# A change to a kernel

A Trainium2 kernel in Tile for eight cores. Each change is traced through the code before it is run; then its result is given, and at the end why.

## The inputs

From the reference program:

~~~python
D_MODEL = 1024
BATCH = 1
SEQ = 512
DEPTH = 2
GRID_W = 64
CTX_LEN = 256
EPS = 1e-6
N_MOD = 6
POOL_GROUPS = 4
POOL_GDIM = D_MODEL // 16
POOL_DIM = POOL_GROUPS * POOL_GDIM
POOL_WINDOWS = (2, 4, 8, 16)
SSD_HEADS = 4
SSD_HEAD_DIM = 64
SSD_INNER = SSD_HEADS * SSD_HEAD_DIM
SSD_GROUPS = 2
SSD_STATE = 64
SSD_CONV = 5
SSD_CHUNK = 128
SSD_DIRS = 2
SSD_XBC = SSD_INNER + 2 * SSD_GROUPS * SSD_STATE
SSD_PROJ = SSD_INNER + SSD_XBC + SSD_DIRS * SSD_HEADS
ATTN_HEADS = 4
ATTN_KV_HEADS = 2
HEAD_DIM = 128
ATTN_REP = ATTN_HEADS // ATTN_KV_HEADS
ATTN_DIM = ATTN_HEADS * HEAD_DIM
KV_DIM = ATTN_KV_HEADS * HEAD_DIM
ATTN_PROJ = ATTN_DIM + 2 * KV_DIM
Q_BLOCK = 128
ROPE_THETA = 10000.0
D_MIX = POOL_DIM + SSD_INNER + ATTN_DIM
D_IN = POOL_DIM + SSD_PROJ + ATTN_PROJ
D_FF = -(-(8 * D_MODEL) // (3 * 256)) * 256
kernel_name = 'hybrid_pool_ssd_gqa_dit_block'
_drawn_inputs = setup_float32
def setup_float32(seed: int = 0) -> dict:
    key = jax.random.key(0)
    ks = jax.random.split(key, 24)
    f32 = jnp.float32
    def nrm(k, shape, scale):
        return jax.random.normal(k, shape, f32) * scale
    dt0 = jnp.exp(jax.random.uniform(ks[13], (DEPTH, SSD_DIRS, SSD_HEADS), f32, math.log(1e-3), math.log(1e-1)))
    return {
        'x': nrm(ks[0], (BATCH, SEQ, D_MODEL), 1.0),
        'c': nrm(ks[1], (BATCH, D_MODEL), 1.0),
        'ctx': nrm(ks[2], (BATCH, CTX_LEN, D_MODEL), 1.0),
        'c_ctx': nrm(ks[3], (D_MODEL,), 1.0),
        'norm1_w': 1.0 + nrm(ks[4], (DEPTH, D_MODEL), 0.05),
        'norm2_w': 1.0 + nrm(ks[5], (DEPTH, D_MODEL), 0.05),
        'w_mod': nrm(ks[6], (DEPTH, D_MODEL, N_MOD * D_MODEL), 0.5 * D_MODEL ** -0.5),
        'b_mod': nrm(ks[7], (DEPTH, N_MOD * D_MODEL), 0.02),
        'w_in': nrm(ks[8], (DEPTH, D_MODEL, D_IN), D_MODEL ** -0.5),
        'pool_w': nrm(ks[9], (DEPTH, POOL_GROUPS, POOL_GDIM, POOL_GDIM), POOL_GDIM ** -0.5),
        'pool_scale': 1.0 + nrm(ks[10], (DEPTH, POOL_DIM), 0.1),
        'conv_w': nrm(ks[11], (DEPTH, SSD_CONV, SSD_XBC), SSD_CONV ** -0.5),
        'conv_b': nrm(ks[12], (DEPTH, SSD_XBC), 0.02),
        'dt_bias': dt0 + jnp.log(-jnp.expm1(-dt0)),
        'a_log': jnp.log(jax.random.uniform(ks[14], (DEPTH, SSD_DIRS, SSD_HEADS), f32, 1.0, 16.0)),
        'd_skip': 1.0 + nrm(ks[15], (DEPTH, SSD_DIRS, SSD_HEADS), 0.1),
        'ssd_norm_w': 1.0 + nrm(ks[16], (DEPTH, SSD_INNER), 0.05),
        'q_norm_w': 1.0 + nrm(ks[17], (DEPTH, HEAD_DIM), 0.05),
        'k_norm_w': 1.0 + nrm(ks[18], (DEPTH, HEAD_DIM), 0.05),
        'w_out': nrm(ks[19], (DEPTH, D_MIX, D_MODEL), D_MIX ** -0.5),
        'w1': nrm(ks[20], (DEPTH, D_MODEL, D_FF), D_MODEL ** -0.5),
        'w3': nrm(ks[21], (DEPTH, D_MODEL, D_FF), D_MODEL ** -0.5),
        'w2': nrm(ks[22], (DEPTH, D_FF, D_MODEL), D_FF ** -0.5),
    }
def setup_float32(seed=0):
    import zlib
    import numpy as np
    out = dict(_drawn_inputs(seed))
    spreads = {}
    factors = {'ctx': 4.852,
     'norm1_w': 3.055,
     'pool_scale': 2.761,
     'conv_b': 8.0,
     'd_skip': 8.0,
     'ssd_norm_w': 5.096,
     'q_norm_w': 8.0,
     'k_norm_w': 8.0}
    for name, (base, spread) in spreads.items():
        noise = np.random.default_rng([zlib.crc32(name.encode()), seed]).standard_normal(out[name].shape)
        drawn = base * np.exp(spread * noise) if base else spread * noise
        out[name] = jnp.asarray(drawn.astype(out[name].dtype))
    for name, factor in factors.items():
        out[name] = (out[name] * factor).astype(out[name].dtype)
    return out
def setup_inputs():
    return {k: jnp.asarray(v).astype(jnp.bfloat16) for k, v in setup_float32(0).items()}
~~~

## The kernel

This version passes the check below. Parts that the changes do not touch are left out, as marked.

~~~python
import numpy as np
import ml_dtypes
import concourse.bass as bass
from concourse import mybir
BF = mybir.dt.bfloat16
F32 = mybir.dt.float32
AF = mybir.ActivationFunctionType
OP = mybir.AluOpType
AX = mybir.AxisListType
GRP = [list(range(8))]
EPS = 1e-6
NEG = -1.0e30
# ... lines 13 to 94 left out
def kernel(tc, ins, outs):
    nc = tc.nc
    pe, dve, act, gp, sp = nc.tensor, nc.vector, nc.scalar, nc.gpsimd, nc.sync
# ... lines 98 to 103 left out
    with contextlib.ExitStack() as es:
        cpool = es.enter_context(tc.sbuf_pool(name="const", bufs=1))
        wp = es.enter_context(tc.sbuf_pool(name="weights", bufs=1))
        ap_ = es.enter_context(tc.sbuf_pool(name="acts", bufs=1))
        tp = es.enter_context(tc.sbuf_pool(name="tmp", bufs=2))
        ps = es.enter_context(tc.psum_pool(name="psum", bufs=4))
        def psS(shape, dt=F32, tag="s", bufs=4):
            return ps.tile(shape, dt, name=tag, tag=tag, bufs=bufs)
        def psB(shape, dt=F32):
            return ps.tile(shape, dt, name="b", tag="b", bufs=2)
# ... lines 114 to 134 left out
        ident = cpool.tile([128, 128], BF, name="ident")
        ones = cpool.tile([128, 128], BF, name="ones")
# ... lines 137 to 158 left out
        def wpieces(l, nm):
            dct, c0, c1 = {"wxb": (wxb, 512, 1032), "wkv": (wkv, 1544, 2056), "wq": (wq, 1032, 1544), "wpz": (wpz, 0, 512)}[nm]
# ... lines 161 to 171 left out
        for (c0, n, off) in ((0, 64, bass.ds(hs_r * 64, 64)), (64, 64, bass.ds(g_r * 64 + 256, 64)), (128, 128, slice(384, 512))):
# ... lines 173 to 260 left out
        AS = {}
        def mod_as(l, which):
            sc = mod[l][:, (1 + 3 * which) * 8:(2 + 3 * which) * 8]
            A = cpool.tile([128, 8, 2], F32, name=f"A{l}{which}")
# ... lines 265 to 271 left out
        xsT = ap_.tile([128, 8, 96], F32, name="xsT")
# ... lines 273 to 276 left out
        for q in range(2):
# ... lines 278 to 280 left out
            qs = slice(4 * q, 4 * q + 4)
# ... lines 282 to 288 left out
        wrm = cpool.tile([128, 512], BF, name="wrm")
# ... lines 290 to 294 left out
        def stats(src, n, nsplit=1, sq=None):
            if sq is None:
                sq = tp.tile([128, 8, 96], BF, name="sq")
                m = 8 // nsplit
                for q in range(nsplit):
                    act.activation(sq[:, q * m:(q + 1) * m, 0:n], src[:, q * m:(q + 1) * m], AF.Square)
            pss = psS([128, 96])
            for k in range(8):
                pe.matmul(pss[:, 0:n], onesd[:], sq[:, k, 0:n], start=(k == 0), stop=(k == 7))
            rs = tp.tile([128, 96], F32, name="rs")
            rstd(rs[:, 0:n], pss[:, 0:n], 1.0, "rsl")
            return rs
        br1 = lambda a, ci, n: a[:, :, ci].unsqueeze(2).to_broadcast([128, 8, n])
        def adaln_half(src, H, T1, h, A, S, dst, lo, pre, rs):
# ... lines 309 to 315 left out
            for ci, a0, a1 in regs:
                o = dst[:, :, a0:a1] if lo is None else t1[:, :, a0:a1]
                dve.tensor_tensor(o, t1[:, :, a0:a1], br1(S, ci, a1 - a0), OP.add)
            if lo is not None:
                act.copy(dst, t1)
                gp.tensor_tensor(lo, t1, dst, OP.subtract)
        def pre_k(src, T, T1, h, kk, A):
            ks = slice(4 * kk, 4 * kk + 4)
            H = T // 2
            for ci, a0, a1 in [(0, 0, 32)] + ([(1, 32, 48)] if H == 48 else []):
                if h is None:
                    v = lambda a: a[:, ks, 0:T].rearrange("p k (h t) -> p k h t", h=2)[:, :, :, a0:a1]
                    dve.tensor_tensor(v(T1), v(src), A[:, ks, ci].unsqueeze(2).unsqueeze(3).to_broadcast([128, 4, 2, a1 - a0]), OP.mult)
                else:
                    v = lambda a: a[:, ks, h * H + a0:h * H + a1]
                    dve.tensor_tensor(v(T1), v(src), A[:, ks, ci].unsqueeze(2).to_broadcast([128, 4, a1 - a0]), OP.mult)
        def fin_k(T1, H, h, kk, rs, S, dst):
            ks = slice(4 * kk, 4 * kk + 4)
            t1 = T1[:, ks, h * H:(h + 1) * H]
            dve.tensor_tensor(t1, t1, rs.unsqueeze(1).to_broadcast([128, 4, H]), OP.mult)
            for ci, a0, a1 in [(0, 0, 32)] + ([(1, 32, 48)] if H == 48 else []):
                dve.tensor_tensor(dst[:, ks, a0:a1], t1[:, :, a0:a1], S[:, ks, ci].unsqueeze(2).to_broadcast([128, 4, a1 - a0]), OP.add)
# ... lines 338 to 340 left out
        def layer_consts(l):
            c2 = cpool.tile([96, 2, 128], F32, name="c2", tag="c2")
            s2 = cpool.tile([96, 2, 128], F32, name="s2", tag="s2")
            cos = tf[0:96, TF_COS:TF_COS + 128]
            sin = tf[0:96, TF_SIN:TF_SIN + 128].rearrange("p (a f t) -> p a f t", a=2, f=2)
            for j in range(2):
                w = qkw[:, j, l]
                gp.tensor_tensor(c2[:, j], cos, w, OP.mult)
                for hf in range(2):
                    w_ = w.rearrange("p (a f t) -> p a f t", a=2, f=2)[:, :, 1 - hf]
                    gp.tensor_tensor(s2[:, j].rearrange("p (a f t) -> p a f t", a=2, f=2)[:, :, hf], sin[:, :, hf], w_, OP.mult)
            C6[l], S6[l] = c2, s2
        def conv_consts(l):
            pcw = psS([128, 16], BF)
            pe.transpose(pcw[:, 0:6], cwst[0:6, l, 0:128], ident[0:6, 0:6])
            pe.transpose(pcw[:, 8:14], cwst[0:6, l, 128:256], ident[0:6, 0:6])
            cwc = cpool.tile([128, 16], F32, name=f"cwc{l}")
            cwb = cpool.tile([128, 2], BF, name=f"cwb{l}")
            cbs = cpool.tile([128, 2], F32, name=f"cbs{l}")
# ... lines 360 to 363 left out
            def pe_part():
                pcb = psS([128, 1])
                pe.matmul(pcb[:], tb[:, TB_SELC:TB_SELC + 128], cwb[:, 0:1], start=True, stop=True)
                return pcb
            def dve_part(pcb):
                cwm = cpool.tile([128, 2, 5, 128], BF, name="cwm", tag="cwm")
                for k in range(5):
                    (gp if l else dve).tensor_scalar(cwm[:, 0, k], ident[:], cwc[:, k:k + 1], None, OP.mult)
                for k in range(5):
                    (gp if l else dve).tensor_scalar(cwm[:, 1, k], tb[:, TB_SELC:TB_SELC + 128], cwc[:, 8 + k:9 + k], None, OP.mult)
                cw[l], cbias[l] = cwm, cbs
                hm = tp.tile([128, 3, 8], F32, name="hm")
                dve.tensor_tensor(hm[:], hv[:, :, l * 8:(l + 1) * 8],
                                  tf[:, TF_OHB:TF_OHB + 8].unsqueeze(1).to_broadcast([128, 3, 8]), OP.mult)
                h3 = cpool.tile([128, 3], F32, name=f"h3{l}")
# ... lines 379 to 381 left out
            def act_part():
                ea = cpool.tile([128, 1], F32, name=f"ea{l}")
                act.activation(ea[:], hsel[l][:, 1:2], AF.Exp)
                ncA[l] = ea
            return pe_part, dve_part, act_part
        def fold_consts(l):
            pp = psS([128, 4], BF)
            pe.transpose(pp[:], psc[0:4, l], ident[0:4, 0:4])
            sc_ = cpool.tile([128, 4], F32, name=f"scol{l}")
            dve.tensor_copy(sc_[:], pp[:])
            psl = cpool.tile([64, 4], F32, name=f"psl{l}")
            dve.tensor_copy(psl[:], pp[0:64, :])
            scol[l] = sc_
            pscl[l] = psl
        xpad = ap_.tile([128, 2, 776], BF, name="xpad")
# ... lines 397 to 403 stand in the diff
        ysrc = ap_.tile([64, 8, 96], BF, name="ysrc")
        gp.memset(ysrc[:], 0.0)
        def table(name):
            act.preload_act_table_set(name)
        pidv = nc.vector.partition_id()
        dirv = pidv % 2
        FW, BW = (4, 5, 0, 1, 2, 3), (5, 4, 3, 2, 1, 0)
# ... lines 411 to 415 left out
        rs0 = stats(xsT[:], 96, sq=sq0)
        warm(8)
        load_wo(0)
        hi = ap_.tile([128, 8, 96], BF, name="hi")
        lo = ap_.tile([128, 8, 96], BF, name="lo")
        T1 = new_t1()
        mod_red(0, 0, 16)
        mod_as(0, 0)
        hv48 = lambda a, h: a[:, :, 48 * h:48 * h + 48]
        for l in range(2):
            last = l == 1
            A, S = AS[l, 0]
            if l == 0:
                for h in range(2):
                    adaln_half(hv48(xsT, h), 48, T1, h, A, S, None, None, True, None)
# ... lines 431 to 441 stand in the diff
                for j in range(4):
                    o = (pxx[:, 0], pxx[:, 1], pbc[:, 0], pcd[:, 0:96])[j]
                    for k in range(8):
# ... lines 445 to 461 stand in the diff
            xBr = ap_.tile([128, 8, 96], BF, name="xBr")
            Cr = ap_.tile([128, 8, 96], BF, name="Cr")
            dtr = ap_.tile([96, 8, 8], F32, name="dtr")
            with tc.collective(replica_groups=GRP, shared_outs=[xBr[:], Cr[:], dtr[:]], sems=3) as cc:
                s0, s1, s2 = cc.sems
                cc.remote_dma_broadcast_einops(xBr[:], xBs[:], remote_sem=s0, rearrange="R p S f -> S p R f")
                cc.remote_dma_broadcast_einops(Cr[:], Cs[:], remote_sem=s1, repeat="R p f -> S p R f")
                cc.remote_dma_broadcast_einops(dtr[:], dts[:], remote_sem=s2, repeat="R p f -> S p R f")
# ... lines 470 to 472 left out
            hls = (hi, lo) if HL[l] else (hi,)
            nh = len(hls)
            def proj(o, p, w, c0, c1, ks=range(8)):
                for k in ks:
                    pe.matmul(o, p[:, k], w[:, k, c0:c1], start=(k == 0 and p is hi), stop=(k == 7 and p is hls[-1]))
            sm = lambda nm, dt=F32, n=6: tp.tile([128, n], dt, name=nm, bufs=1)
            pq = psS([96, 512])
            proj(pq[:], hi, wq[l], 0, 512)
# ... lines 481 to 485 left out
            pk = psS([96, 256])
            for p in hls:
                proj(pk[:], p, wkv[l], 0, 256)
            for j, src in enumerate((xBr, Cr)):
                v = src[:].rearrange("p r (h t) -> p (r h) t", h=2)
                gp.tensor_copy(xpad[:, j, 2:514].rearrange("p (a t) -> p a t", t=32), v[:, :, 0:32])
                gp.tensor_copy(xpad[:, j, 518:774].rearrange("p (a t) -> p a t", t=16), v[:, :, 32:48])
# ... lines 493 to 500 left out
            def rope(eng, h0, n, src):
                j = 1 if h0 else 0
                r1 = tp.tile([96, n, 128], F32, name=f"r1{j}", tag=f"r{j}")
                r2 = tp.tile([96, n, 128], F32, name=f"r2{j}", tag=f"r{j}")
                eng.tensor_tensor(r1[:], src, C6[l][:, j].unsqueeze(1).to_broadcast([96, n, 128]), OP.mult)
                s5 = S6[l][:, j].rearrange("p (a f t) -> p a f t", a=2, f=2)
                for hf in range(2):
                    eng.tensor_tensor(v5(r2[:])[:, :, :, hf], v5(src)[:, :, :, 1 - hf],
                                      s5[:, :, hf].unsqueeze(1).to_broadcast([96, n, 2, 32]), OP.mult)
                yield
                eng.tensor_tensor(r1[:], r1[:], r2[:], OP.add)
                yield
                rkb = rk[:, h0:h0 + n].unsqueeze(2).to_broadcast([96, n, 128])
                if HL[l]:
                    eng.tensor_tensor(r2[:], r1[:], rkb, OP.mult)
# ... lines 516 to 518 left out
                else:
                    eng.tensor_tensor(qkh[:, h0:h0 + n], r1[:], rkb, OP.mult)
                    yield
                yield
            hold[0] = act.copy(qcp[:], pq[:].rearrange("p (h c) -> p h c", c=128))
# ... lines 524 to 528 left out
            for h in range(4):
                act.activation(sqk[:, h], qcp[:, h], AF.Square, accum_out=ssk[:, h:h + 1])
            rstd(rk[:, 0:4], ssk[:, 0:4], 1.0 / 128.0, "rql")
            act.copy(kcp[:], pk[:].rearrange("p (h c) -> p h c", c=128))
            rq = rope(dve, 0, 4, qcp[:])
            next(rq)
            pv_ = psS([96, 256])
            for k in range(8):
                pe.matmul(pv_[:], hi[:, k], wkv[l][:, k, 256:512], start=(k == 0), stop=(k == 7))
            dto = tp.tile([96, 8, 8], F32, name="dto", bufs=1)
            dtt = tp.tile([96, 8], F32, name="dtt", bufs=1)
            dve.tensor_tensor(dto[:], dtr[:], tf[0:96, TF_OHB:TF_OHB + 8].unsqueeze(1).to_broadcast([96, 8, 8]), OP.mult)
            dve.tensor_reduce(dtt[:], dto[:], axis=AX.X, op=OP.add)
            pdt = psS([128, 6])
# ... lines 543 to 551 left out
            dve.scalar_tensor_tensor(ab[:], vdt[:], -1.0, vdt[:], OP.mult, OP.max)
            act.activation(ex[:], ab[:], AF.Exp, scale=-1.0)
            act.activation(ln[:], ex[:], AF.Ln, bias=1.0)
            for h in range(2):
                act.activation(sqk[:, h], kcp[:, h], AF.Square, accum_out=ssk[:, 4 + h:5 + h])
            rstd(rk[:, 4:6], ssk[:, 4:6], 1.0 / 128.0, "rkl")
            for _ in rope(gp, 4, 2, kcp[:]):
# ... lines 559 to 561 left out
            dve.tensor_scalar(a_[:], dt_[:], ncA[l][:, 0:1], -1.0, OP.mult, OP.mult)
            def conv(j):
                pc = psB([128, 1024])
                for c0, o, n in ((0, 0, 512), (512, 516, 256)):
                    for k in range(5):
                        pe.matmul(pc[:, c0:c0 + n], cw[l][:, j, k], xpad[:, j, o + k:o + k + n], start=(k == 0), stop=(k == 4))
                return pc
            pcX = conv(0)
            pcs = psS([128, 2, 6])
            pe.matmul(pcs[:, 0], tf[:, TF_TRI:TF_TRI + 128], a_[:], start=True, stop=True)
            pe.matmul(pcs[:, 1], onesf[:], a_[:], start=True, stop=True)
            tms = ap_.tile([96, 8, 160], BF, name="tms")
            zr = tp.tile([96, 256], F32, name="zr", bufs=1)
            act.copy(tms[:, :, 0:128].rearrange("p (v r) c -> p v r c", v=2),
                     pv_[:].rearrange("p (v c) -> p v c", v=2).unsqueeze(2).to_broadcast([96, 2, 4, 128]))
# ... lines 577 to 582 left out
            dve.tensor_tensor(c18[:, :, 2], res[:], c18[:, :, 1], OP.subtract)
            dve.tensor_tensor(dd[:], pcs[:, 1], csl[:], OP.subtract)
            act.activation(Dd[:], dd[:], AF.Exp)
            act.activation(et[:], pcs[:, 1], AF.Exp)
            next(rq)
            ppz = psS([96, 512])
            for k in range(8):
                pe.matmul(ppz[:], hi[:, k], wpz[l][:, k, 0:512], start=(k == 0), stop=(k == 7))
# ... lines 591 to 598 stand in the diff
            atk = [ap_.tile([128, 8, 96], BF, name=f"atk{j}") for j in range(nh)]
            for j, src in enumerate((qkh, qkl)[0:nh]):
                pTq = psS([128, 4, 96], BF)
                for h in range(4):
                    pe.transpose(pTq[:, h], src[:, h], ident[0:96, 0:96])
                dve.tensor_copy(atq[:, :, 48 * j:48 * j + 48], pTq[:].rearrange("p h (f t) -> p (h f) t", f=2))
            for j, src in enumerate((qkh, qkl)[0:nh]):
                pTk = psS([128, 2, 96], BF)
                for h in range(2):
                    pe.transpose(pTk[:, h], src[:, 4 + h], ident[0:96, 0:96])
                (act.copy if j == 0 else dve.tensor_copy)(
                    atk[j][:].rearrange("p (v r) t -> p v r t", v=2), pTk[:].unsqueeze(2).to_broadcast([128, 2, 4, 96]))
            table("silu_and_others")
            XB = ap_.tile([128, 768], BF, name="XB")
            Cc = ap_.tile([128, 768], BF, name="Cc")
            zs = ap_.tile([96, 256], F32, name="zs")
            pcC = conv(1)
            act.activation(XB[:], pcX[:, 0:768], AF.Silu, bias=cbias[l][:, 0:1])
            act.activation(Cc[:], pcC[:, 0:768], AF.Silu, bias=cbias[l][:, 1:2])
            act.activation(zs[:], zr[:], AF.Silu)
# ... lines 619 to 623 left out
            aqr = ap_.tile([128, 8, 48 * nh], BF, name="aqr", tag="hr00")
            akr = [ap_.tile([128, 8, 96], BF, name=f"akr{j}") for j in range(nh)]
            tmr = ap_.tile([96, 8, 160], BF, name="tmr", tag="hr10")
            with tc.collective(replica_groups=GRP, shared_outs=[aqr[:], tmr[:]] + [a[:] for a in akr], sems=2 + nh) as cc:
                jobs = [(tmr, tms), (aqr, atq), (akr[0], atk[0])] + ([(akr[1], atk[1])] if nh == 2 else [])
                for sem, (o, i_) in zip(cc.sems, jobs):
                    cc.remote_dma_broadcast_einops(o[:], i_[:], remote_sem=sem, rearrange="R p S f -> S p R f")
                for sem, (o, i_) in zip(cc.sems, jobs):
                    cc.wait_inc(sem, 16, acquire=[o[:]])
            pX = psS([128, 6, 128], BF)
            for i in range(6):
                pe.transpose(pX[:, i], XB[:, i * 128:(i + 1) * 128], ident[:])
            Xp = tp.tile([128, 6, 64], BF, name="Xp", bufs=1)
            Xd = tp.tile([128, 6, 64], BF, name="Xd", bufs=1)
            Bt = tp.tile([128, 6, 64], BF, name="Bt", bufs=1)
            dve.tensor_copy(Bt[:], pX[:, :, 64:128])
            dve.tensor_tensor(Xp[:], pX[:, :, 0:64], dt_[:].unsqueeze(2).to_broadcast([128, 6, 64]), OP.mult)
            dve.tensor_tensor(Xd[:], Xp[:], Dd[:].unsqueeze(2).to_broadcast([128, 6, 64]), OP.mult)
            p3f = p3[:].rearrange("k j t -> k (j t)")
# ... lines 643 to 668 stand in the diff
            qc = ap_.tile([128, 2, 384], BF, name="qc")
            for j in range(nh):
                hold[0] = dve.tensor_copy(qc[:, j, 0:256].rearrange("p (r t) -> p r t", t=32), aqr[:, :, 48 * j:48 * j + 32])
                dve.tensor_copy(qc[:, j, 256:384].rearrange("p (r t) -> p r t", t=16), aqr[:, :, 48 * j + 32:48 * j + 48])
            if l == 0:
                load_wmod(0, 2048, 6144)
                load_w13(l, 0)
# ... lines 676 to 679 left out
            def scores(qt):
                if qt < 2:
                    qv = lambda j: qc[:, j, qt * 128:(qt + 1) * 128]
                    kv = lambda j, c: akr[j][:, 4 * c:4 * c + 4]
                    pA = psB([128, 2, 512])
                    chunks = [(c, pA[:, c, 0:384]) for c in range(2)]
                    pv = pA[:, :, 0:384]
                    Pd = P_all[:, qt].rearrange("p (c r) t -> p c (r t)", c=2)
                else:
                    qv = lambda j: qc[:, j, 256:384]
                    kv = lambda j, c: akr[j][:].rearrange("p r (h t) -> p r h t", h=2)[:, :, :, 32:48]
                    pA = psS([128, 256])
                    chunks = [(0, pA[:])]
                    pv = pA[:].rearrange("p (a t) -> p a t", t=16)
                    Pd = P_all[:, 2].rearrange("p r (h t) -> p (r h) t", h=2)[:, :, 32:48]
                for c, o in chunks:
                    pe.matmul(o, qv(0), kv(0, c), start=True, stop=(nh == 1))
                    if nh == 2:
                        pe.matmul(o, qv(0), kv(1, c), start=False, stop=False)
                        pe.matmul(o, qv(1), kv(0, c), start=False, stop=True)
                sco[qt] = (pv, Pd)
            mxs, rss, dgs = {}, {}, {}
            def smax(qt):
                mx = tp.tile([128, 1], F32, name=f"mx{qt}", bufs=1)
                dve.tensor_reduce(mx[:], sco[qt][0], axis=AX.XY, op=OP.max)
                nm = tp.tile([128, 1], F32, name=f"nm{qt}", bufs=1)
                i = dve.tensor_scalar(nm[:], mx[:], -sc, None, OP.mult)
                mxs[qt] = nm
                return i
            def sexp(qt):
                pv, Pd = sco[qt]
                rss[qt] = tp.tile([128, 1], F32, name=f"rs{qt}", bufs=1)
                act.activation(Pd, pv, AF.Exp, scale=sc, bias=mxs[qt][:, 0:1], accum_out=rss[qt][:])
            def sdiag(qt):
                rr = tp.tile([128, 1], F32, name=f"rr{qt}", bufs=1)
                dve.reciprocal(rr[:], rss[qt][:])
                dg = tp.tile([128, 128], BF, name=f"dg{qt}", bufs=1)
                dve.tensor_scalar(dg[:], ident[:], rr[:, 0:1], None, OP.mult)
                dgs[qt] = dg
            def transp(qt, engs):
                for q4 in range(2):
                    pTt = psS([96, 4, 128])
                    for r in range(4):
# ... lines 723 to 731 stand in the diff
                                         Pst[64:128, bass.ds(b0, 1)].rearrange("p o c -> p (o c)"),
                                         et[64:128, bass.ds(b0, 1)],
                                         pst[64:128, bass.ds(b0, 1)].rearrange("p o c -> p (o c)"), OP.mult, OP.add)
            smax(0)
            sexp(0)
            scores(1)
            Pb = tp.tile([128, 6, 64], BF, name="Pb", bufs=1)
            dve.tensor_copy(Pb[64:128], Pst[64:128])
            M = tp.tile([128, 768], BF, name="M", tag="sq")
            dve.tensor_tensor(M[:, 0:512], pSs[0][:], E[:, 0:512], OP.mult)
            smax(1)
            sexp(1)
            dve.tensor_tensor(M[:, 512:768], pSs[1][:], E[:, 512:768], OP.mult)
            sdiag(0)
            pys = [psS([64, 512]), psS([64, 256])]
            for i in range(4 if last else 6):
# ... lines 748 to 758 stand in the diff
            u = tmr[:, :, 128:160]
            pe.matmul(pP[:], pm(0), u, start=True, stop=False)
            pe.matmul(pP[:, 1:8], pm(1), u[:, 0:7], start=False, stop=False)
            pe.matmul(pP[:, 0:7], pm(2), u[:, 1:8], start=False, stop=False)
            pe.matmul(pP[:, 0:1], pm(3), u[:, 0:1], start=False, stop=False)
            pe.matmul(pP[:, 7:8], pm(4), u[:, 7:8], start=False, stop=True)
            pls = ap_.tile([96, 8, 32], BF, name="pls")
            act.copy(pls[:], pP[:])
            if not last:
                scores(2)
            yv = ysrc[:].rearrange("p r (h t) -> p (r h) t", h=2)
            dve.scalar_tensor_tensor(yv[:, :, 0:32], XB[0:64, 0:512].rearrange("p (a t) -> p a t", t=32),
                                     hsel[l][0:64, 2:3], pys[0][:].rearrange("p (a t) -> p a t", t=32), OP.mult, OP.add)
            if not last:
                dve.scalar_tensor_tensor(yv[:, :, 32:48], XB[0:64, 512:768].rearrange("p (a t) -> p a t", t=16),
                                         hsel[l][0:64, 2:3], pys[1][:].rearrange("p (a t) -> p a t", t=16),
                                         OP.mult, OP.add)
            ysr = ap_.tile([64, 8, 96], BF, name="ysr")
            plr = ap_.tile([96, 8, 32], BF, name="plr")
            if l == 0:
                mod_mm(0, 16, 48, "0b")
                mb = cpool.tile([128, 8, 64], F32, name="modr", tag="modr")
            with tc.collective(replica_groups=GRP, shared_outs=[ysr[:], plr[:]] + ([mb[:]] if l == 0 else []), sems=3 - l) as cc:
                s1, s2 = cc.sems[0:2]
                cc.remote_dma_broadcast_einops(plr[:], pls[:], remote_sem=s2, rearrange="R p S f -> S p R f")
                cc.remote_dma_broadcast_einops(ysr[:], ysrc[:], remote_sem=s1, rearrange="R p S f -> S p R f")
                if l == 0:
                    cc.remote_dma_broadcast_einops(mb[:], modp[0, 16][:].rearrange("p a b -> p (a b)"), remote_sem=cc.sems[2],
                                                   repeat="R p f -> S p R f")
                    modp[0, 16] = mb
                cc.wait_inc(s1, 16, acquire=[ysr[:]])
# ... lines 790 to 796 stand in the diff
            sdiag(1)
            if l == 0:
                load_wmod(1, 0, 6144)
                hold[0] = None
            pv(0)
            transp(1, "ad")
            if not last:
                sdiag(2)
                pv(1)
                transp(2, "ad")
            pg = psS([96, 4, 64])
# ... lines 808 to 818 stand in the diff
                act.activation(gq[:, 128 * g:128 * g + 128], gt[:, 128 * g:128 * g + 128], AF.Square,
                               accum_out=gs[:, g:g + 1])
            pooled = ap_.tile([64, 4, 96], BF, name="pooled")
            act.copy(pooled[:], pp_[:])
            if l == 0:
                mod_red(0, 16, 48)
                mod_as(0, 1)
            gr = tp.tile([96, 2], F32, name="gr", bufs=1)
            rstd(gr[:], gs[:], 1.0 / 128.0, "grl")
            stg = ap_.tile([96, 4, 64], BF, name="stg")
# ... lines 829 to 840 stand in the diff
                                               rearrange="R p S f -> S p R f")
                cc.wait_inc(cc.sems[0], 16, acquire=[aor[:]])
            T = 64 if last else 96
            ppw = psS([64, 4, 96])
            for j in range(4):
                pe.matmul(ppw[:, j], pwst[:, l, j], pooled[:, j], start=True, stop=True)
            pmx = psS([128, 4, 96], BF)
            for j in range(4):
                pe.transpose(pmx[64:128, j], stg[:, j], ident[0:96, 0:96])
            mx8 = ap_.tile([128, 4, 96], BF, name="mx8")
            for p0, src, scl in ((0, ppw[:], pscl[l][:]), (64, pmx[64:128], scol[l][64:128])):
                if last:
                    dve.tensor_tensor(mx8[p0:p0 + 64, :, 0:64].rearrange("p j (h t) -> p j h t", h=2),
                                      src.rearrange("p j (h t) -> p j h t", h=2)[:, :, :, 0:32],
                                      scl.unsqueeze(2).unsqueeze(3).to_broadcast([64, 4, 2, 32]), OP.mult)
                else:
                    dve.tensor_tensor(mx8[p0:p0 + 64], src, scl.unsqueeze(2).to_broadcast([64, 4, 96]), OP.mult)
            pmo = [psS([128, 2, T]) for _ in range(4)]
            pof = lambda d: pmo[d // 2][:, d % 2]
            g1 = mod[l][:, 16:24]
            if last:
                xs1 = ap_.tile([128, 8, 64], F32, name="xs1")
                cur = xs1
            else:
                cur = xsT
            A2, S2 = AS[l, 1]
            T1 = new_t1()
            h2 = ap_.tile([128, 2, 8, 48], BF, name="h2")
# ... lines 869 to 872 left out
            for d in range(8):
# ... lines 874 to 876 left out
                if d % 2:
# ... lines 878 to 880 left out
                    for ci, a0, a1 in ((0, 0, 32), (1, 32, 48))[0:1 if last else 2]:
                        dve.tensor_tensor(v(tg[:, :, 0:T], a0, a1), v(pmo[q][:], a0, a1),
                                          g1[:, 2 * q:2 * q + 2, ci].unsqueeze(2).unsqueeze(3).to_broadcast([128, 2, 2, a1 - a0]), OP.mult)
                    xo_ = xsT[:, 2 * q:2 * q + 2]
                    eng = dve if q == 3 else gp
                    if last:
# ... lines 887 to 889 left out
            H = T // 2
            for kk in range(2):
                pre_k(cur, T, T1, None, kk, A2)
            rs2 = stats(cur[:], T, 4)
            table("silu_and_others")
            for h in range(2):
                for kk in range(2):
                    fin_k(T1, H, h, kk, rs2[:, h * H:(h + 1) * H], S2, h2[:, h])
            NP = 8 * nt
            g2 = mod[l][:, 40:48]
            hrs = [[ap_.tile([128, 8, 4, nt], BF, name="hr", tag=f"hr{h}{kk}") for kk in range(2)] for h in range(2)]
            with tc.collective(replica_groups=GRP, shared_outs=[t[:] for hh in hrs for t in hh], sems=4) as cc:
                for i in range(4):
                    cc.remote_dma_broadcast_einops(hrs[i // 2][i % 2][:], h2[:, i // 2, 4 * (i % 2):4 * (i % 2) + 4, 0:nt],
                                                   remote_sem=cc.sems[i], repeat="R p k f -> S p R k f")
# ... lines 905 to 911 left out
            def ffn_up(half, hook=None):
                hr = hrs[half]
                G = tp.tile([128, 3, 384], BF, name="G", bufs=2)
# ... lines 915 to 922 left out
                def glu(f):
                    fn = fns[f]
                    p1, p3 = pp13[f, 0], pp13[f, 1]
# ... lines 926 to 951 left out
            def ffn_down(half, G, hook=None):
                ys = ap_.tile([128, 2, 8, 4, nt], BF, name="ys", tag=f"u{half}")
                for d in range(8):
                    pY = psS([128, 384])
                    for f in range(3):
                        fn = 128 if f < 2 else 96
                        pe.matmul(pY[:, 0:NP], w2[l][0:fn, f, d * 128:(d + 1) * 128], G[0:fn, f, 0:NP],
                                  start=(f == 0), stop=(f == 2))
                    dst = ys[:, d // 4, :, d % 4]
                    src = pY[:, 0:NP].rearrange("p (r t) -> p r t", t=nt)
                    if last:
                        if d % 2:
                            act.activation(dst, src, AF.Copy, scale=g2[:, d, 0:1])
                        else:
                            dve.tensor_scalar(dst, src, g2[:, d, 0:1], None, OP.mult)
                    else:
                        (act.copy if d % 2 else dve.tensor_copy)(dst, src)
                    if hook:
                        hook(d)
                return ys
            def new_yr(half):
                yrs[half] = [ap_.tile([128, 8, 4 * nt], BF, name="yr", tag=f"hr{half}{c}") for c in range(2)]
                return [t[:] for t in yrs[half]]
            def rs_send(cc, sems, half, ys):
                for c in range(2):
                    cc.remote_dma_broadcast_einops(yrs[half][c][:], ys[:, c].rearrange("p r d t -> p r (d t)"),
                                                   remote_sem=sems[c], rearrange="R p S f -> S p R f")
# ... lines 979 to 981 left out
            def ffn_rs(half, ys):
                with tc.collective(replica_groups=GRP, shared_outs=new_yr(half), sems=2) as cc:
                    rs_send(cc, cc.sems, half, ys)
                    rs_wait(cc, cc.sems, half)
            def ffn_add(half, c, src, xo):
                d0 = 4 * c
                cs_ = cur[:, d0:d0 + 4, H * half:H * half + H]
                if last:
# ... lines 990 to 992 left out
                for ci, a0, a1 in ((0, 0, 32), (1, 32, 48)):
                    dve.tensor_tensor(tg[:, :, a0:a1], src[:, :, a0:a1],
                                      g2[:, d0:d0 + 4, ci].unsqueeze(2).to_broadcast([128, 4, a1 - a0]), OP.mult)
# ... lines 996 to 1001 left out
            def ffn_sum(half, c, xo):
                pR = psS([128, 4, nt])
                for r in range(8):
                    pe.matmul(pR[:].rearrange("p d t -> p (d t)"), ident[:], yrs[half][c][:, r], start=(r == 0), stop=(r == 7))
                ffn_add(half, c, pR[:], xo)
            def new_xo():
                return tp.tile([128, 8, 32], BF, name="xo") if last else None
            def out_tr(xo, ot, c):
                po = psB([32, 4, 128], BF)
                for k in range(4):
                    pe.transpose(po[:, k], xo[:, 4 * c + k], ident[:])
                (act.copy if c else dve.tensor_copy)(ot[:], po[:].rearrange("p k c -> p (k c)"))
# ... lines 1014 to 1017 left out
            def out_send(cc, c, sem, orr, ot):
                cc.remote_dma_broadcast_einops(orr[c][:], ot[c][:], remote_sem=sem, repeat="R p f -> S p R f")
# ... lines 1020 to 1022 left out
            c1 = {}
            def up0(f):
                if f == 0:
                    layer_consts(1)
                    c1["pe"], c1["dve"], c1["act"] = conv_consts(1)
                elif f == 1:
                    c1["dve"](c1["pe"]())
# ... lines 1030 to 1032 left out
            G0 = ffn_up(0, None if last else up0)
            ys0 = ffn_down(0, G0)
            ffn_rs(0, ys0)
            xo0 = new_xo()
            if not last:
                T1 = new_t1()
                def up1(f):
                    if f < 2:
                        ffn_red(0, f, None)
                        pre_k(xsT, 96, T1, 0, f, AS[1, 0][0])
                G1 = ffn_up(1, up1)
                table("natural_log_exp_and_others")
# ... lines 1045 to 1061 stand in the diff
                    cs4 = slice(4 * c, 4 * c + 4)
                    pR = psB([128, 4, nt])
                    for r in range(8):
                        pe.matmul(pR[:].rearrange("p d t -> p (d t)"), ident[:], yrs[1][c][:, r], start=(r == 0), stop=(r == 7))
# ... lines 1066 to 1073 stand in the diff
                    fin_k(T1, 48, 1, kk, rs[:, 0:48], S, hv48(hi, 1))
                for ks in ((0, 1, 2, 3), (4, 5, 6, 7)):
                    for j in (0, 1):
                        for k in ks:
# ... lines 1078 to 1083 stand in the diff
                G1 = ffn_up(1, lambda f: ffn_red(0, f, xo0) if f < 2 else None)
                ys1 = ffn_down(1, G1)
                ot0 = new_ot()
                for c in range(2):
                    out_tr(xo0, ot0[c], c)
                orr = out_tiles(0)
                with tc.collective(replica_groups=GRP, shared_outs=new_yr(1) + [orr[0][:], orr[1][:]], sems=4) as cc:
                    rs_send(cc, cc.sems, 1, ys1)
# ... lines 1092 to 1113 left out
~~~

## The check

Each version is built for the chip and then run in the instruction-level simulator with its race detector on. The run must end, and the outputs must be finite and agree with the reference within bounds. A version can fail by a data race, a semaphore race, a deadlock, NaN or inf, wrong values, a read of memory that it has not written, or a refusal by the build. The simulator fills memory that was never written with NaN and refuses most reads of bytes that still belong to an earlier tile. Tile gives a tile its slot at its first write; tiles of one tag take their slots in the order in which the code first writes them, while other ready work may be reordered; a deadlock over slots is found when the kernel is built.

## Change 1, to the kernel above

~~~diff
--- before.py
+++ after.py
@@ -397,7 +397,9 @@
         gp.memset(xpad[:], 0.0)
         P_all = ap_.tile([128, 3, 8, 96], BF, name="P_all")
         gp.memset(P_all[:, 2], 0.0)
-        nones = cpool.tile([3, 128], BF, name="nones")
+        nones = cpool.tile([128, 128], BF, name="nones")
+        p3 = cpool.tile([128, 6, 128], BF, name="p3")
+        gp.memset(p3[:], 0.0)
         gp.memset(nones[:], -1.0)
         Pst = ap_.tile([128, 6, 64], F32, name="Pst")
         gp.memset(Pst[:], 0.0)
@@ -431,11 +433,11 @@
                 for h in range(2):
                     adaln_half(hv48(xsT, h), 48, T1, h, A, S, hv48(hi, h), hv48(lo, h) if HL[0] else None, False,
                                rs0[:, 48 * h:48 * h + 48])
-            xBs = ap_.tile([128, 8, 96], BF, name="xBs")
-            Cs = ap_.tile([128, 96], BF, name="Cs")
             dts = ap_.tile([96, 8], F32, name="dts")
             W = wxb[l]
             if l == 0:
+                xBs = ap_.tile([128, 8, 96], BF, name="xBs")
+                Cs = ap_.tile([128, 96], BF, name="Cs")
                 pxx = psS([128, 2, 96])
                 pbc = psS([128, 2, 96])
                 pcd = psS([128, 104])
@@ -445,17 +447,20 @@
                         pe.matmul(o, W[:, k, 128 * j:128 * j + 128], hi[:, k], start=(k == 0), stop=(k == 7))
             else:
                 pxx, pbc, pcd = proj1
-            xd = xBs[:].rearrange("p (j m d) t -> p j m d t", j=2, m=2)
-            for m in range(2):
-                dve.tensor_copy(xd[0:64, :, m], pxx[64 * m:64 * m + 64].unsqueeze(2).to_broadcast([64, 2, 2, 96]))
-                act.copy(xBs[64:128, 4 * m:4 * m + 4], pbc[64 * m:64 * m + 64, 0].unsqueeze(1).to_broadcast([64, 4, 96]))
+            if l == 0:
+                xd = xBs[:].rearrange("p (j m d) t -> p j m d t", j=2, m=2)
+                for m in range(2):
+                    dve.tensor_copy(xd[0:64, :, m], pxx[64 * m:64 * m + 64].unsqueeze(2).to_broadcast([64, 2, 2, 96]))
+                    act.copy(xBs[64:128, 4 * m:4 * m + 4], pbc[64 * m:64 * m + 64, 0].unsqueeze(1).to_broadcast([64, 4, 96]))
+                dve.tensor_copy(Cs[:], pcd[:, 0:96])
+            if l:
+                dve.tensor_copy(Cs[:, 48:96], pcd[:, 48:96])
             pdr = pcd[0:96, 96:104]
             for k in range(8):
                 pe.matmul(pdr, hi[:, k], W[:, k, 512:520], start=(k == 0), stop=(not HL[l] and k == 7))
             if HL[l]:
                 for k in range(8):
                     pe.matmul(pdr, lo[:, k], W[:, k, 512:520], start=False, stop=(k == 7))
-            dve.tensor_copy(Cs[:], pcd[:, 0:96])
             dve.tensor_copy(dts[:], pdr)
             if l == 0:
                 cc_pe, cc_dve, cc_act = conv_consts(0)
@@ -591,8 +596,7 @@
             p3p = psS([3, 6, 128], BF)
             for j in range(6):
                 pe.transpose(p3p[:, j], c18[:, j], ident[:])
-            p3 = tp.tile([3, 6, 128], BF, name="p3", bufs=1)
-            dve.tensor_copy(p3[:], p3p[:])
+            dve.tensor_copy(p3[0:3], p3p[:])
             act.copy(tms[:, :, 128:160], ppz[:, 0:256].rearrange("p (s c) -> p s c", s=8))
             act.copy(zr[:], ppz[:, 256:512])
             atq = ap_.tile([128, 8, 48 * nh], BF, name="atq", tag="u1")
@@ -643,26 +647,11 @@
             pL = psB([128, 1024])
             for c0, c1 in ((0, 4), (4, 6)):
                 o = pL[:, c0 * 128:c1 * 128]
-                pe.matmul(o, ones[0:3], p3f[:, c0 * 128:c1 * 128], start=True, stop=False)
+                pe.matmul(o, ones[:], p3f[:, c0 * 128:c1 * 128], start=True, stop=False)
                 pe.matmul(o, ident[:], tb[:, TB_TRI:TB_TRI + 128].unsqueeze(1).to_broadcast([128, c1 - c0, 128]),
                           start=False, stop=False)
                 for j in range(c0, c1):
                     pe.matmul(pL[:, j * 128:(j + 1) * 128], p3[:, j], nones[:], start=False, stop=(j == c1 - 1))
-            pFs = [psS([128, 512]), psS([128, 256])]
-            for c0, c1 in ((0, 512), (512, 768)):
-                pe.matmul(pFs[c0 // 512][64:128], ones[0:3, 0:64], p3f[:, c0:c1], start=True, stop=True)
-            pst = psS([128, 6, 64])
-            for i in range(6):
-                pe.matmul(pst[64:128, i], Bt[:, i], Xd[:, i], start=True, stop=True)
-            pSs = [psS([128, 512]), psS([128, 256])]
-            for i in range(6):
-                pe.matmul(pSs[i // 4][:, (i % 4) * 128:(i % 4 + 1) * 128], XB[64:128, i * 128:(i + 1) * 128],
-                          Cc[64:128, i * 128:(i + 1) * 128], start=True, stop=True)
-            E = tp.tile([128, 768], BF, name="E", tag="G", bufs=2)
-            F = tp.tile([128, 768], BF, name="F", tag="G", bufs=2)
-            act.activation(E[:], pL[:, 0:768], AF.Exp)
-            for c0, c1 in ((0, 512), (512, 768)):
-                act.activation(F[64:128, c0:c1], pFs[c0 // 512][64:128], AF.Exp)
             sc = 128.0 ** -0.5
             nq = 2 if last else 3
             PT = ap_.tile([96, 8, 384], BF, name="PT", tag="u0")
@@ -723,9 +712,24 @@
                         pe.matmul(pTt[:, r], P_all[:, qt, 4 * q4 + r], dgs[qt][:], start=True, stop=True)
                     cp = act.copy if engs[q4] == "a" else dve.tensor_copy
                     cp(PT[:, 4 * q4:4 * q4 + 4, qt * 128:(qt + 1) * 128], pTt[:])
+            scores(0)
+            pFs = [psS([128, 512]), psS([128, 256])]
+            for c0, c1 in ((0, 512), (512, 768)):
+                pe.matmul(pFs[c0 // 512][64:128], ones[:, 0:64], p3f[:, c0:c1], start=True, stop=True)
+            pst = psS([128, 6, 64])
+            for i in range(6):
+                pe.matmul(pst[64:128, i], Bt[:, i], Xd[:, i], start=True, stop=True)
+            pSs = [psS([128, 512]), psS([128, 256])]
+            for i in range(6):
+                pe.matmul(pSs[i // 4][:, (i % 4) * 128:(i % 4 + 1) * 128], XB[64:128, i * 128:(i + 1) * 128],
+                          Cc[64:128, i * 128:(i + 1) * 128], start=True, stop=True)
+            E = tp.tile([128, 768], BF, name="E", tag="G", bufs=2)
+            F = tp.tile([128, 768], BF, name="F", tag="G", bufs=2)
+            act.activation(E[:], pL[:, 0:768], AF.Exp)
+            for c0, c1 in ((0, 512), (512, 768)):
+                act.activation(F[64:128, c0:c1], pFs[c0 // 512][64:128], AF.Exp)
             Cd = tp.tile([128, 768], BF, name="Cd", tag="sq")
             gp.tensor_tensor(Cd[64:128], Cc[64:128], F[64:128], OP.mult)
-            scores(0)
             for k in range(5):
                 b0, b1 = blk(k), blk(k + 1)
                 dve.scalar_tensor_tensor(Pst[64:128, bass.ds(b1, 1)].rearrange("p o c -> p (o c)"),
@@ -748,11 +752,15 @@
                 o = pys[i // 4][:, (i % 4) * 128:(i % 4 + 1) * 128]
                 pe.matmul(o, Pb[64:128, i], Cd[64:128, i * 128:(i + 1) * 128], start=True, stop=False)
                 pe.matmul(o, Xp[:, i], M[:, i * 128:(i + 1) * 128], start=False, stop=True)
-            NQ = nq * 128
+            aos = ap_.tile([128, 8, 48], BF, name="aos")
             def pv(qt):
                 qs = slice(qt * 128, (qt + 1) * 128)
+                pO = psB([128, 128])
                 for r in range(8):
-                    pe.matmul(pO[:, qs], tmr[:, r, 0:128], PT[:, r, qs], start=(r == 0), stop=(r == 7))
+                    pe.matmul(pO[:], tmr[:, r, 0:128], PT[:, r, qs], start=(r == 0), stop=(r == 7))
+                n = 32 if qt < 2 else 16
+                dst = aos[:, 4 * qt:4 * qt + 4, 0:32] if qt < 2 else aos[:, :, 32:48]
+                (dve.tensor_copy if qt == nq - 1 else act.copy)(dst, pO[:].rearrange("p (r t) -> p r t", t=n))
             transp(0, "ad" if last else "aa")
             pm = lambda m: tb[0:96, TB_POOL + 96 * m:TB_POOL + 96 * (m + 1)]
             pP = psS([96, 8, 32])
@@ -790,7 +798,6 @@
                 cc.wait_inc(s2, 16, acquire=[plr[:]])
                 if l == 0:
                     cc.wait_inc(cc.sems[2], 16, acquire=[mb[:]])
-            pO = psB([128, 384])
             if not last:
                 hold[0] = smax(2)
                 sexp(2)
@@ -808,11 +815,12 @@
             for h in range(4):
                 for d in range(2):
                     pe.matmul(pg[:, h], ysr[:, 2 * h + d], ident[0:64, 0:64], start=(d == 0), stop=(d == 1))
+            gt = tp.tile([96, 256], F32, name="gt", tag="r1")
+            dve.tensor_tensor(gt[:], pg[:].rearrange("p h c -> p (h c)"), zs[:], OP.mult)
+            pv(nq - 1)
             pp_ = psS([64, 4, 96], BF)
             for j in range(4):
                 pe.transpose(pp_[:, j], plr[:, 2 * j:2 * j + 2].rearrange("p a c -> p (a c)"), ident[0:96, 0:96])
-            gt = tp.tile([96, 256], F32, name="gt", tag="r1")
-            dve.tensor_tensor(gt[:], pg[:].rearrange("p h c -> p (h c)"), zs[:], OP.mult)
             gq = tp.tile([96, 256], F32, name="gq", tag="r1")
             gs = tp.tile([96, 2], F32, name="gs", bufs=1)
             for g in range(2):
@@ -829,12 +837,7 @@
             dve.tensor_tensor(stg[:].rearrange("p (g h) c -> p g h c", g=2),
                               gt[:].rearrange("p (g h c) -> p g h c", g=2, h=2),
                               gr[:].unsqueeze(2).unsqueeze(3).to_broadcast([96, 2, 2, 64]), OP.mult)
-            pv(nq - 1)
             nt = 32 if last else 48
-            aos = ap_.tile([128, 8, 48], BF, name="aos")
-            act.copy(aos[:, :, 0:32], pO[:, 0:256].rearrange("p (r t) -> p r t", t=32))
-            if not last:
-                dve.tensor_copy(aos[:, :, 32:48], pO[:, 256:384].rearrange("p (r t) -> p r t", t=16))
             aor = ap_.tile([128, 8, 48], BF, name="aor")
             with tc.collective(replica_groups=GRP, shared_outs=[aor[:]], sems=1) as cc:
                 cc.remote_dma_broadcast_einops(aor[:, :, 0:nt], aos[:, :, 0:nt], remote_sem=cc.sems[0],
@@ -1045,17 +1048,36 @@
                 c1["act"]()
                 hi = ap_.tile([128, 8, 96], BF, name="hi")
                 A, S = AS[1, 0]
-                ys1 = ffn_down(1, G1)
+                xBs = ap_.tile([128, 8, 96], BF, name="xBs")
+                Cs = ap_.tile([128, 96], BF, name="Cs")
+                def evac1(h):
+                    xd = xBs[:].rearrange("p (j m d) t -> p j m d t", j=2, m=2)
+                    hs_ = slice(48 * h, 48 * h + 48)
+                    for m in range(2):
+                        dve.tensor_copy(xd[0:64, :, m, :, hs_], pxx[64 * m:64 * m + 64, :, hs_].unsqueeze(2).to_broadcast([64, 2, 2, 48]))
+                        act.copy(xBs[64:128, 4 * m:4 * m + 4, hs_], pbc[64 * m:64 * m + 64, 0, hs_].unsqueeze(1).to_broadcast([64, 4, 48]))
+                st1 = {}
+                def dn1(d):
+                    if d == 0:
+                        st1["sq"] = tp.tile([128, 8, 96], BF, name="sq")
+                        act.activation(st1["sq"][:, :, 0:48], hv48(xsT, 0), AF.Square)
+                    elif d == 2:
+                        st1["rs"] = stats(None, 48, sq=st1["sq"])
+                    elif d in (4, 6):
+                        fin_k(T1, 48, 0, d // 2 - 2, st1["rs"][:, 0:48], S, hv48(hi, 0))
+                ys1 = ffn_down(1, G1, dn1)
                 ffn_rs(1, ys1)
-                rs1 = stats(hv48(xsT, 0), 48)
-                for kk in range(2):
-                    fin_k(T1, 48, 0, kk, rs1[:, 0:48], S, hv48(hi, 0))
                 pxx, pbc, pcd = psS([128, 2, 96]), psS([128, 2, 96]), psS([128, 104])
                 proj1 = (pxx, pbc, pcd)
                 po = lambda j, h: (pxx[:, 0], pxx[:, 1], pbc[:, 0], pcd[:, 0:96])[j][:, 48 * h:48 * h + 48]
                 for j in range(4):
                     for k in range(8):
                         pe.matmul(po(j, 0), wxb[1][:, k, 128 * j:128 * j + 128], hi[:, k, 0:48], start=(k == 0), stop=(k == 7))
+                evac1(0)
+                dve.tensor_copy(Cs[:, 0:48], pcd[:, 0:48])
+                pwm = psB([128, 512])
+                for _ in range(5):
+                    pe.matmul(pwm[:], ident[:], wrm[:], start=True, stop=True)
                 sq = tp.tile([128, 8, 96], BF, name="sq")
                 pss = psS([128, 96])
                 for c in range(2):
@@ -1066,8 +1088,12 @@
                     ffn_add(1, c, pR[:], None)
                     act.activation(sq[:, cs4, 0:48], xsT[:, cs4, 48:96], AF.Square)
                     pre_k(xsT, 96, T1, 1, c, A)
+                pwm = psB([128, 512])
                 for k in range(8):
                     pe.matmul(pss[:, 0:48], onesd[:], sq[:, k, 0:48], start=(k == 0), stop=(k == 7))
+                    if k in (3, 7):
+                        for _ in range(2):
+                            pe.matmul(pwm[:], ident[:], wrm[:], start=True, stop=True)
                 rs = tp.tile([128, 96], F32, name="rs")
                 rstd(rs[:, 0:48], pss[:, 0:48], 1.0, "rsl")
                 for kk in range(2):
@@ -1078,6 +1104,8 @@
                             pe.matmul(po(j, 1), wxb[1][:, k, 128 * j:128 * j + 128], hi[:, k, 48:96],
                                       start=(k == 0 and j == 0), stop=(k == 7 and j == 1))
                 for j in (2, 3):
+                    if j == 3:
+                        evac1(1)
                     for k in range(8):
                         pe.matmul(po(j, 1), wxb[1][:, k, 128 * j:128 * j + 128], hi[:, k, 48:96], start=(k == 0), stop=(k == 7))
             else:
~~~

### Trace

1. Hunks in order.
   - `nones` grows to 128 partitions; `p3` becomes a zeroed const tile.
   - `xBs`/`Cs` are allocated under `l == 0`, and their evacuation in layer 1 splits.
   - The `Cs` copy moves before the `pdr` matmuls.
   - The `p3` copy writes only `p3[0:3]`.
   - `pL` uses `ones[:]`. The `pFs`, `pst`, `pSs`, `E`, `F` block moves after the definitions, behind `scores(0)`.
   - `pv` takes a tag "b" tile per call and writes `aos`; the old `pO` goes.
   - `gt` and `pv(nq - 1)` move up.
   - The end of layer 0 gains `evac1`, `dn1` and `pwm`.

2. `p3` and `nones`. With K=128, do unwritten rows enter? `gp.memset(p3[:], 0.0)` covers all 128 partitions, and `dve.tensor_copy(p3[0:3], p3p[:])` replaces rows 0 to 2. Rows 3 to 127 stay 0 in both layers, since no printed line in the kernel's own scope writes them. In `glu`, `p1, p3 = ...` binds a local of that function. `nones` is memset whole to -1, so 0 * -1 adds 0. The third factor is `ones[:]`: its tile is [128, 128], but its fill is in lines left out. If it is filled whole, the sums equal the three-row sums. The layer-1 rewrite of `p3[0:3]` follows layer 0's matmul reads through Tile's dependencies. Bytes: 6*128*2 = 1536 per partition either way, and 256 for `nones` either way.

3. `pFs[...][64:128]` with `ones[:, 0:64]`: K=128 and M=64, output at partition 64, so column tile 64 with operands starting at partition 0. The widths match `p3f[:, c0:c1]`, 512 then 256 columns, one bank each.

4. The moved block and slots of tag "b" (2 slots). First writes run pcX b0, pcC b1, pL b0 after the `XB` activation, pA(0) b1 after `Cc`, pA(1) b0 after `E`. Can pA(1) wait on something behind it? `E` needs only `pL`, and `scores(1)` is written after `E`, `F` and `sexp(0)`. No cycle.
   Tag "s": pFs0, pFs1, pst, pSs0 fill four slots, and pSs1 needs one of them released, such as pFs0's, which the first `F` activation gives. That activation waits on `E`'s place in the ACT queue, and `E` on `pL`, whose matmuls precede. So pSs1 is reached. `pst` frees after the five-trip `Pst` loop, which needs only `pst`, `et` and `Pst`. `Cd` then `M` keep their order under tag "sq".
   `scores(0)` stands after `sco`, `qc` and its own definition; `sexp` is called later, with `sc` set above.

5. `pv`. For qt=0 and qt=1 the 128 columns split as r=4, t=32 into `aos[:, 4 * qt:4 * qt + 4, 0:32]`: rows 0 to 3, then 4 to 7. The old `pO[:, 0:256]` with t=32 gave the same rows. For qt=2, n=16 gives r=8, into `aos[:, :, 32:48]`. In layer 1, nq=2, so columns 0:32 are written and `nt = 32` sends only those. All sent bytes are written.
   Slots: pO(0) b1 after `sexp(0)`, pO(1) b0 after `sexp(1)`, pO(2) b1 after the ACT copy of pO(0). Each `pv(qt)` follows `transp(qt, ...)`: `transp(0)` earlier, `transp(1)` before `pv(1)`, `transp(2)` before the last. In layer 1, `transp(1)` precedes `pv(nq - 1)`. The 8-matmul group starts at r=0 and stops at r=7 in its own bank. `gt` reads `pg` and `zs`, both made earlier; `gq` takes the other "r1" slot. `NQ` is removed; no printed line reads it.

6. `Cs` before `pdr`. Does the `pdr` start flag harm columns 0:96 of the bank? The Trainium skill's PSUM page says `first_mm` clears bits over the bank, not data, and these columns are finished. DVE reading and PE writing one bank would collide, but Tile serializes accesses of two engines to a bank. Layer 1 copies only 48:96 here; 0:48 was copied after the h=0 projection.

7. `dn1`, called after each d. d=0: Square of `hv48(xsT, 0)` into columns 0:48 of a "sq" tile; half 0 was finished by `ffn_red(0, f, None)` in `up1`. d=2: `stats(None, 48, sq=...)` skips the branch that would touch `src`, and reads `sq[:, k, 0:48]`, exactly what was written. d=4 gives kk=0, d=6 gives kk=1; `pre_k` for h=0 wrote both halves of `T1`. `hi`, `A`, `S` are bound above. The `pss` tile takes one of four "s" slots among pY tiles and frees on `rstd`. Each pY frees on its copy, so no wait closes on itself.

8. `evac1`. Shapes: `xd[0:64, :, m, :, hs_]` is [64, 2, 2, 48]; the source [64, 2, 48] with `unsqueeze(2)` broadcasts to it. The ACT side is [64, 4, 48] both ways. h=0, m=0: partitions 0:64 of `pxx`; m=1: 64:128. Over h=0 and h=1 every byte of `xBs` is written before layer 1's broadcast. The old `xBs` and `Cs` were last read by layer 0's broadcast, so the new tile's first write waits for that.
   Question: does evacuating h=0 meet the later groups wrongly? The later j=0, k=0 start clears the `pxx` bank's bits; j=1 then overwrites at clear bits in columns 48:96 and accumulates. Columns 0:48 keep data and were already read. `evac1(1)` runs at j=3, after j=0, 1 and all eight of j=2. It reads finished `pxx` and `pbc`, and j=3 fills `pcd`, read in layer 1 by `Cs[:, 48:96]`.

9. `pwm`. Tag "s" holds pxx, pbc, pcd, pss: four slots, all full, and nothing printed asks a fifth until `pxx` or `pbc` is evacuated. Tag "b": pwm b0, pR(0) b1, pR(1) b0 once the five matmuls end, second pwm b1 once `ffn_add` has read pR(0). Of the warm matmuls on the second `pwm`, the two at k = 3 sit between steps of the `pss` group and the two at k = 7 behind its stop, in another bank, so its bits are untouched. `pwm` is never read, which leaves no stale consumer. `wrm` is filled in lines left out, where `warm(8)` already runs.
   Is `pxx` released for layer 1's `pq`? Yes, after `evac1(1)`, which depends on no layer-1 work.

10. Weighing. No fault follows from the printed lines. The riskiest new access is the K=128 read of `p3` with `ones[:]`, closed for `p3` by `gp.memset(p3[:], 0.0)`, with the fill of `ones` unseen. Next is the split `xBs`, closed by `evac1(1)` standing at `j == 3`. The forecast is that the version passes; the remaining doubt lies in the left-out lines and slot waits around the layer boundary.

Verdict before the run: it passes the check (chance of passing: 85 in 100).

### Result

The version passed the check.

## Why change 1 passed

A near version read memory that it had not written, or went out of bounds:

~~~text
concourse.bass_interp.WorkerFailure: Worker process crashed during simulation: 1 (exit code 1), 2 (exit code 1), 3 (exit code 1), 4 (exit code 1), 5 (exit code 1), 6 (exit code 1), 7 (exit code 1), 8 (exit code 1)
Worker 1 raised RuntimeError: Attempt to read data for psum tensor s_1434 (id: 86) accessed memory that's potentially conflicting with
- s_1486 (line 111, id: 94)
(The other workers' errors are in this exception's `raised`, and on stderr.)
~~~

From that version to this one:

~~~diff
--- before.py
+++ after.py
@@ -454,4 +454,6 @@
                     act.copy(xBs[64:128, 4 * m:4 * m + 4], pbc[64 * m:64 * m + 64, 0].unsqueeze(1).to_broadcast([64, 4, 96]))
                 dve.tensor_copy(Cs[:], pcd[:, 0:96])
+            if l:
+                dve.tensor_copy(Cs[:, 48:96], pcd[:, 48:96])
             pdr = pcd[0:96, 96:104]
             for k in range(8):
@@ -1047,7 +1049,4 @@
                 hi = ap_.tile([128, 8, 96], BF, name="hi")
                 A, S = AS[1, 0]
-                pxx, pbc, pcd = psS([128, 2, 96]), psS([128, 2, 96]), psS([128, 104])
-                proj1 = (pxx, pbc, pcd)
-                po = lambda j, h: (pxx[:, 0], pxx[:, 1], pbc[:, 0], pcd[:, 0:96])[j][:, 48 * h:48 * h + 48]
                 xBs = ap_.tile([128, 8, 96], BF, name="xBs")
                 Cs = ap_.tile([128, 96], BF, name="Cs")
@@ -1058,5 +1057,4 @@
                         dve.tensor_copy(xd[0:64, :, m, :, hs_], pxx[64 * m:64 * m + 64, :, hs_].unsqueeze(2).to_broadcast([64, 2, 2, 48]))
                         act.copy(xBs[64:128, 4 * m:4 * m + 4, hs_], pbc[64 * m:64 * m + 64, 0, hs_].unsqueeze(1).to_broadcast([64, 4, 48]))
-                    dve.tensor_copy(Cs[:, hs_], pcd[:, hs_])
                 st1 = {}
                 def dn1(d):
@@ -1070,8 +1068,12 @@
                 ys1 = ffn_down(1, G1, dn1)
                 ffn_rs(1, ys1)
+                pxx, pbc, pcd = psS([128, 2, 96]), psS([128, 2, 96]), psS([128, 104])
+                proj1 = (pxx, pbc, pcd)
+                po = lambda j, h: (pxx[:, 0], pxx[:, 1], pbc[:, 0], pcd[:, 0:96])[j][:, 48 * h:48 * h + 48]
                 for j in range(4):
                     for k in range(8):
                         pe.matmul(po(j, 0), wxb[1][:, k, 128 * j:128 * j + 128], hi[:, k, 0:48], start=(k == 0), stop=(k == 7))
                 evac1(0)
+                dve.tensor_copy(Cs[:, 0:48], pcd[:, 0:48])
                 pwm = psB([128, 512])
                 for _ in range(5):
~~~

The place most easily broken is the second half of `Cs`. `evac1(1)` runs at `if j == 3:`, before the j = 3 matmuls write `pcd` columns 48:96. Here `evac1` reads only `pxx` and `pbc`, whose h = 1 groups (j = 0, 1 and j = 2) are finished by then. The `pcd` columns are copied later, by `dve.tensor_copy(Cs[:, 48:96], pcd[:, 48:96])` under `if l:` in layer 1, after the j = 3 loop. Columns 0:48 are copied by their own line after the h = 0 projection.

In the near version `evac1` itself held `dve.tensor_copy(Cs[:, hs_], pcd[:, hs_])`. With h = 1 it read `pcd` columns 48:96 before any matmul of that tile had written them. Tag "s" recycles its four slots, and a `pY` tile of `ffn_down` is [128, 384], so it covers those columns. The checker refuses most reads of bytes that still belong to an earlier-written tile. The message names only `s_1434` and `s_1486`; likely they are `pcd` and a `pY` tile. The rule is the simulator's, seen in the message; that the read stands before the write is seen in the code.

On a chip. No chip run of this version is shown, and a pass in the simulator leaves that open.

The trace in hindsight. The forecast was right. Step 9 misplaces `warm(8)`, whose call stands in a printed line and not in the lines left out. Step 8 decided it: it placed `evac1(1)` "after j=0, 1 and all eight of j=2", noted that it reads "finished `pxx` and `pbc`", and left `pcd` to the layer-1 `Cs[:, 48:96]` copy. That is the order the near version broke.

Step 2 rested on the left-out fill of `ones`, step 7 on the left-out body of `ffn_red`, and step 9 on the left-out fill of `wrm`. The pass settles these for the simulator only: rows of `ones` against zero rows of `p3` gave no NaN. That no slot wait at the layer boundary closed a cycle is settled by the build.

To carry over. When an evacuation is split by halves and moved inside a matmul loop, check for each PSUM tile it reads that the matmuls for exactly those columns stand before the call.
